# A change to a kernel

A Trainium2 kernel in raw Bass. Each change is traced through the code before it is run; then its result is given, and at the end why.

## The inputs

From the reference program:

~~~python
D_MODEL = 1024
BATCH = 1
SEQ = 256
DEPTH = 2
CTX_LEN = 256
GRID_W = 64
EPS = 1e-6
A_WIDTH = D_MODEL // 4
A_HEADS = 4
A_HEAD_DIM = A_WIDTH // A_HEADS
CHUNK = 128
B_WIDTH = D_MODEL // 2
B_HEADS = 4
B_V_DIM = B_WIDTH // B_HEADS
B_QK_DIM = B_V_DIM // 2
ROPE_AXIS_DIM = B_QK_DIM // 2
ROPE_THETA = 10000.0
Q_BLOCK = 128
C_WIDTH = D_MODEL // 4
C_CONV = 31
MIX_WIDTH = A_WIDTH + B_WIDTH + C_WIDTH
QK_COLS = B_HEADS * 2 * B_QK_DIM
COL_A = 0
COL_Q = COL_A + 2 * A_WIDTH
COL_K = COL_Q + QK_COLS
COL_V = COL_K + QK_COLS
COL_C = COL_V + B_WIDTH
IN_COLS = COL_C + 2 * C_WIDTH
D_FF = ((8 * D_MODEL // 3 + 127) // 128) * 128
FFN_CONV = 3
F32 = jnp.float32
CHUNK_2 = 64
HEAD_DIM = 64
ROT_DIM = HEAD_DIM // 4
ROPE_THETA_2 = 500000.0
N_HEADS_A = 6
N_HEADS_B = 5
N_HEADS_C = 5
WIDTH_A = N_HEADS_A * HEAD_DIM
WIDTH_B = N_HEADS_B * HEAD_DIM
WIDTH_C = N_HEADS_C * HEAD_DIM
MIX_WIDTH_2 = WIDTH_A + WIDTH_B + WIDTH_C
IDX_HEADS = 8
IDX_DIM = 64
TOPK_MAX = 256
def setup_inputs(seed=0):
    out = dict(first_inputs(seed))
    for name, value in second_inputs(seed + 1).items():
        if name != "x":
            out[name + "_2"] = value
    return out
def setup_inputs(seed=0):
    import zlib
    import numpy as np
    out = dict(_drawn_inputs(seed))
    spreads = {}
    factors = {'ln_v_g': 3.315,
     'ln_v_b': 7.24,
     'b_s': 7.297,
     'q_norm_g': 5.54,
     'k_norm_g': 5.204,
     'conv_b': 8.0,
     'ln_c_g': 4.159,
     'ln_c_b': 8.0,
     'ffn_conv_b': 4.86,
     'ada_b_2': 5.612,
     'norm1_g_2': 5.146,
     'rel_bias_2': 4.992,
     'norm2_g_2': 3.903}
    for name, (base, spread) in spreads.items():
        noise = np.random.default_rng([zlib.crc32(name.encode()), seed]).standard_normal(out[name].shape)
        drawn = base * np.exp(spread * noise) if base else spread * noise
        out[name] = __import__('jax').numpy.asarray(drawn.astype(out[name].dtype))
    for name, factor in factors.items():
        out[name] = (out[name] * factor).astype(out[name].dtype)
    return out
~~~

## The kernel

This version passes the check below. Parts that the changes do not touch are left out, as marked.

~~~python
import math
import numpy as np
import concourse.bass as bass
from concourse import mybir
from concourse.alu_op_type import AluOpType as ALU
F32 = mybir.dt.float32
F32R = mybir.dt.float32r
I32 = mybir.dt.int32
ACT = mybir.ActivationFunctionType
AX = mybir.AxisListType.X
P = 128
D = 1024
KT = D // P
T = 256
TT = T // P
EPS = 1e-6
DEPTH = 2
FF = 2816
HT = FF // P
# ... lines 20 to 25 left out
GROUP = KT * P
FCHUNK = 2 * GROUP
DOWN_K = HT // 2
DOWN_KS = (0, 6, DOWN_K)
MODCHUNK = 2048
# ... lines 31 to 48 left out
B2_CHUNKS = 37
# ... lines 50 to 58 left out
class Token:
    def __init__(self, sem, count, loops):
        self.sem, self.count, self.loops = sem, count, loops
class Sem:
    def __init__(self, prog, name):
        self.prog, self.name, self.h, self.count = prog, name, prog.nc.alloc_semaphore(name), 0
        prog.sems.append(self)
    def add(self, n):
        self.count += n
        return Token(self, self.count, tuple(self.prog.loops))
    def now(self):
        return self.add(0)
# ... lines 71 to 74 left out
COLUMN_GROUPS = ((0, 2 * P, 0, KT), (P, 2 * P, 0, KT))
def value_groups(k0):
    return tuple((n * GROUP, 512, k0 + 2 * n, 2) for n in range(2))
class Loop:
    def __init__(self, number, turns):
        self.number, self.turns, self.it, self.open = number, turns, None, True
class Prog:
# ... lines 82 to 84 left out
    def value(self, token, turns_back=0):
        v = token.count
        for loop in token.loops:
            k = self.plan.per_turn.get((token.sem.name, loop.number), 0)
# ... lines 89 to 93 left out
        if turns_back:
            k = self.plan.per_turn.get((token.sem.name, self.loops[-1].number), 0)
            v = v - turns_back * k
        return v
    def loop(self, turns, body):
        loop = Loop(self.n_loops, turns)
        self.n_loops += 1
        start = [s.count for s in self.sems]
# ... lines 102 to 106 left out
        loop.open = False
# ... lines 108 to 112 left out
class Engine:
    CREDIT = 2048
    def __init__(self, prog, name, e):
        self.prog, self.e, self.sem, self.seen = prog, e, Sem(prog, "steps_" + name), {}
        e.sem_inc(self.sem.h, self.CREDIT)
        self.sem.count = self.CREDIT
    def wait(self, *tokens):
        for t in tokens:
            key = (t.sem.name, t.loops)
            if t.loops == tuple(self.prog.loops) and self.seen.get(key, 0) >= t.count:
                continue
            self.e.wait_ge(t.sem.h, self.prog.value(t))
            if t.loops == tuple(self.prog.loops):
                self.seen[key] = t.count
    def did(self, instruction):
        instruction.then_inc(self.sem.h, 1)
        return self.sem.add(1)
    def dma(self, out, in_, sem):
        self.e.dma_start(out, in_).then_inc(sem.h, 16)
        return sem.add(16)
class Slot:
    def __init__(self, prog, name, ap, free=()):
        self.prog, self.name, self.ap, self.free, self.home = prog, name, ap, list(free), ()
        self.turns, self.held = None, False
    def claim(self, engine):
        engine.wait(*self.free)
        if self.prog.loops and self.home != tuple(self.prog.loops):
            for t in self.prog.plan.released.get((self.prog.loops[-1].number, self.name), []):
                sem = next(s for s in self.prog.sems if s.name == t[0])
                token = Token(sem, t[1], tuple(self.prog.loops))
                engine.e.wait_ge(sem.h, self.prog.value(token, turns_back=1))
        return self.ap
    def release(self, *tokens):
        self.free, self.home = list(tokens), tuple(self.prog.loops)
        if self.held:
            self.held = False
            self.turns.idle.append(self)
        if self.prog.loops and not self.prog.final:
            self.prog.plan.released[(self.prog.loops[-1].number, self.name)] = [
                (t.sem.name, t.count) for t in tokens]
class Turns:
    def __init__(self, slots):
        self.slots, self.idle = slots, list(slots)
        for s in slots:
            s.turns = self
    def only(self, n):
        aside = self.idle[n:]
        self.idle = self.idle[:n]
        return aside
    def back(self, aside):
        self.idle += aside
    def next(self):
        s = self.idle.pop(0)
        s.held = True
        return s
def interleave(*tasks, beside=()):
    for _ in together(*tasks):
        for b in beside:
            next(b, None)
# ... lines 172 to 178 left out
def abreast(width, tasks):
    waiting, running = list(tasks), []
    while waiting or running:
        while waiting and len(running) < width:
            running.append(waiting.pop(0))
# ... lines 184 to 187 left out
def quickened(task, every):
    for n, _ in enumerate(task):
        if n % every:
            yield
def slowly(task, steps):
    for _ in task:
        for _ in range(steps):
            yield
def in_turn(*tasks):
    for t in tasks:
        yield from t
def build(nc, a, plan, final):
    g = Prog(nc, plan, final)
    PE, ACTE, V, POOL, SP = (Engine(g, n, e) for n, e in (
        ("pe", nc.tensor), ("act", nc.scalar), ("dve", nc.vector), ("pool", nc.gpsimd), ("sp", nc.sync)))
    A = ACTE
# ... lines 204 to 215 left out
    modring = Turns([Slot(g, f"modring{i}", sb(f"modring{i}", MODCHUNK)) for i in range(2)])
    modring_r = rounded("modring1", MODCHUNK)
    mod_full = [Sem(g, f"mod_weights_landed{i}") for i in range(2)]
    param_full = [Sem(g, f"params_landed{i}") for i in range(2)]
    setup_full = Sem(g, "setup_landed")
# ... lines 221 to 231 left out
    params_r = rounded("params1", 2 * GROUP)
# ... lines 233 to 264 left out
    def btile(w, rhs, col, width=512, m=P, kts=KT, n=T, ready=None, pause=KT):
        bank = banks.next()
        bank.claim(PE)
        for k in range(kts):
            if ready is not None:
                PE.wait(ready[k])
# ... lines 271 to 276 left out
        bank = banks.next()
# ... lines 278 to 285 left out
    class Quarters:
        def __init__(self, his):
            self.his, self.waiting, self.landed, self.split_up = Turns(his), [], {}, []
            self.todo, self.unsplit, self.later = [], [], None
            self.ahead = len(his) - 1
            slots = []
# ... lines 292 to 302 left out
        def load(self, src, width, groups):
# ... lines 304 to 306 left out
            to = self.waiting if self.later is None else self.later
# ... lines 308 to 313 left out
        def split(self):
            slot, last, at, stride, k0, nk = self.waiting.pop(0)
            wide = min(stride, GROUP // nk) if nk < KT else P
            def view(ap):
                if wide == stride:
                    return ap[:, at:at + nk * stride].rearrange("p (k m) -> p k m", k=nk)
                return ap[:, :].rearrange("p (k m) -> p k m", k=nk)[:, :, at:at + wide]
            hs = self.his.next()
            hs.claim(A)
            A.wait(self.landed[slot])
            hi = hs.ap[:, 0:nk * wide].rearrange("p (k m) -> p k m", k=nk)
            t = A.did(nc.scalar.activation(hi, view(slot.ap), ACT.Copy))
            V.wait(t)
            nc.vector.tensor_tensor(view(slot.rounded), view(slot.ap), hi.bitcast(F32),
                                    ALU.subtract).then_inc(lo_made.h, 1)
            self.split_up.append([slot, last, hs, hi, view(slot.rounded), k0, nk, lo_made.add(1)])
        def carried(self):
            here = tuple(g.loops)
            for slot in self.landed:
                sem = quarter_full[self.ring.slots.index(slot)]
                self.landed[slot] = Token(sem, sem.count, here)
# ... lines 335 to 337 left out
        def values(self, outs, h_hi, h_lo, last_group):
            while self.waiting and len(self.split_up) <= self.ahead:
                self.split()
            slot, last, hs, hi, lo, k0, nk, made = self.split_up.pop(0)
            PE.wait(made)
            for k in range(nk):
                for w, z in ((hi, h_hi), (hi, h_lo), (lo, h_hi)):
                    for bank, tok, c in outs:
                        start = k0 == 0 and k == 0 and w is hi and z is h_hi
                        stop = last_group and k == nk - 1 and w is lo
                        if tok is None:
                            i = nc.tensor.matmul(bank.ap[:, 0:T], w[:, k, c], z[:, k0 + k, :], start=start, stop=stop)
                        else:
                            i = nc.tensor.matmul(bank.ap[:, 0:c.stop], z[:, k0 + k, tok], w[:, k, c],
                                                 start=start, stop=stop)
                    yield
            t = PE.did(i)
            hs.release(t)
            if last:
                slot.release(t)
                self.refill()
            return t
        def products(self, bank, rhs_hi, rhs_lo, n, start, stop, ready=None, pause=3):
            def split_later():
                while self.waiting and len(self.split_up) < self.ahead + early:
# ... lines 363 to 365 left out
            slot, last, hs, hi, lo, k0, nk, made = self.split_up.pop(0)
            PE.wait(made)
            for k in range(nk):
# ... lines 369 to 371 left out
                if ready is not None:
                    PE.wait(ready[k0 + k])
# ... lines 374 to 385 left out
        def close(self):
            for s in probs_t.slots:
                s.free = [PE.sem.now()]
# ... lines 389 to 408 left out
    def mod_tasks(chunks):
        sums = []
        for j, vectors in chunks:
            for k in mod_over_k(j, vectors):
                if isinstance(k, tuple):
                    sums.append(k)
                    break
                if k == KT - 2:
                    while sums and sum(len(s[1]) for s in sums) + len(vectors) > 2:
                        mod_over_partitions(*sums.pop(0))
                yield
        for s in sums:
            for _ in range(5):
                yield
            mod_over_partitions(*s)
    def mod_over_k(j, vectors):
# ... lines 425 to 427 left out
        last = [None] * len(vectors)
        for ac in accs:
            ac.claim(V)
        for k in range(KT):
            for v, cv in enumerate(vectors):
                w = slot.ap[:, k * 256:(k + 1) * 256]
                if k == 0:
                    last[v] = V.did(nc.vector.tensor_scalar(accs[v].ap[:], w, cv[:, k:k + 1], None, ALU.mult))
                else:
                    V.wait(last[v])
                    last[v] = V.did(nc.vector.scalar_tensor_tensor(
# ... lines 439 to 441 left out
        slot.release(last[-1])
        yield j, accs, last
    def mod_over_partitions(j, accs, last):
        mod_bank.claim(PE)
        for v, ac in enumerate(accs):
            PE.wait(last[v])
# ... lines 448 to 453 left out
    def mod_direct(j):
        slot, landed = load_mod_chunk(j)
        PE.wait(landed, t_c)
        mod_bank.claim(PE)
        both = c_cols[:, 0:2 * KT].rearrange("p (v k) -> p k v", v=2)
        for t in range(2):
            for k in range(KT):
                i = nc.tensor.matmul(mod_bank.ap[:, 0:4].rearrange("p (v t) -> p t v", t=2)[:, t, :],
                                     slot.ap[:, k * 256 + t * P:k * 256 + (t + 1) * P], both[:, k, :],
                                     start=k == 0, stop=k == KT - 1)
            yield
        t_sum = PE.did(i)
        slot.release(t_sum)
        mod_out(j, 2, t_sum)
    lat_c, ctx_c, c2 = (c_cols[:, v * KT:(v + 1) * KT] for v in range(3))
    def mod(layer, which, k, v):
        t = layer * NT2 + which * KT + k
        return mods[:, t, v:v + 1]
    def rstd_of(bank, token, n, scale, tmp=None):
        s = tmp or tmps.next()
        s.claim(A)
        A.wait(token)
        t = A.did(nc.scalar.activation(s.ap[:, 0:n], bank.ap[:, 0:n], ACT.Sqrt, bias=eps, scale=scale))
        bank.release(t)
        V.wait(t)
        return s, V.did(nc.vector.reciprocal(s.ap[:, 0:n], s.ap[:, 0:n]))
    def sum_squares(src, tiles, n, sum_matrix=None, after=()):
        bank = banks.next()
        bank.claim(PE)
        for k in range(tiles):
            sq = tmps.next()
            sq.claim(A)
            A.wait(*after)
            t = A.did(nc.scalar.activation(sq.ap[:, 0:n], src(k), ACT.Square))
            PE.wait(t)
            t = PE.did(nc.tensor.matmul(bank.ap[:, 0:n], sum_matrix if sum_matrix is not None else ones,
                                        sq.ap[:, 0:n], start=k == 0, stop=k == tiles - 1))
            sq.release(t)
        return bank, t
    sqacc = arena[:, ARENA - 2 * T:ARENA]
    def add_squares(k, n, t_x, first=False):
        V.wait(t_x)
        xs = x[:, bass.ds(k, 1), 0:n].rearrange("p a n -> p (a n)")
        if first:
# ... lines 498 to 505 left out
    def x_rstd(n, t_sq):
        scratch = cols.next()
        scratch.claim(A)
        scratch.release(A.did(nc.scalar.activation(scratch.ap[:, 0:1], eps, ACT.Sqrt)))
        bank = banks.next()
        bank.claim(PE)
        PE.wait(t_sq)
        t = PE.did(nc.tensor.matmul(bank.ap[:, 0:n], ones, sqacc[:, 0:n], start=True, stop=True))
        return rstd_of(bank, t, n, 1.0 / D)
    def norm_modulated(layer, norm_g, scale_v, shift_v, n, rs, t_r, parts=None):
# ... lines 516 to 518 left out
        for v in range(n // T):
            base = layer * NT2 + scale_v * KT
            t_a = V.did(nc.vector.scalar_tensor_tensor(
                acoef[:, v, :], mods[:, base:base + KT, v], 1.0, norm_g, ALU.add, ALU.mult))
        V.wait(t_a, t_r)
        h_slot.claim(V)
        ready = []
        if parts:
            hi, lo = parts
            late = []
            def low_part():
# ... lines 530 to 534 left out
                if seg.stop == n:
                    ready.append(t_lo)
            for k in range(KT):
                for v in range(n // T):
                    seg = slice(v * T, (v + 1) * T)
                    tmp, shift = tmps.next(), mod(layer, shift_v, k, v)
                    tmp.claim(V)
                    t = V.did(nc.vector.scalar_tensor_tensor(
                        tmp.ap[:, 0:T], x[:, k, seg], acoef[:, v, k:k + 1], rs.ap[:, seg], ALU.mult, ALU.mult))
                    A.wait(t)
                    t_hi = A.did(nc.scalar.activation(hi[:, k, seg], tmp.ap[:, 0:T], ACT.Identity, bias=shift))
                    late.append((k, seg, tmp, shift, t_hi))
# ... lines 547 to 549 left out
            rs.release(t)
            acoef_slot.release(t)
            return ready
        for k in range(KT):
            for v in range(n // T):
                seg = slice(v * T, (v + 1) * T)
                t = V.did(nc.vector.scalar_tensor_tensor(
                    h[:, k, seg], x[:, k, seg], acoef[:, v, k:k + 1], rs.ap[:, seg], ALU.mult, ALU.mult))
                A.wait(t)
                t_h = A.did(nc.scalar.activation(h[:, k, seg], h[:, k, seg], ACT.Identity,
                                                 bias=mod(layer, shift_v, k, v)))
            ready.append(t_h)
        rs.release(t)
        acoef_slot.release(t)
        return ready
# ... lines 565 to 572 left out
    def project_residual(layer, which, n, src, ready, late=None):
        V.wait(mods_done[0])
        for c in range(2):
            slot, landed = next_chunk()
            PE.wait(landed)
            for i in range(4):
                k = c * 4 + i
                bank, t_pe = yield from btile(slot.ap, src, i * P, n=n, ready=ready)
                t = residual(bank, t_pe, k, lambda v: mod(layer, which, k, v), n)
                t = add_squares(k, n, t, first=k == 0)
# ... lines 583 to 587 left out
    hid = arena[:, 0:HT * 2 * T].rearrange("p (k n) -> p k n", k=HT)
    def gate_value_chunk(j):
        return a["w_ffn"][bass.ds(j, 1)].rearrange("a p n -> p (a n)")
    def down_chunk(j):
        return a["w_downh"][bass.ds(j, 1)].rearrange("a p n -> p (a n)")
    def ffn_parts(n):
        each = len(probs_t.slots) // 2
        his = [Slot(g, f"hi{i}", probs_r[i], [t for s in probs_t.slots[i * each:(i + 1) * each] for t in s.free])
               for i in range(2)]
        if n == 2 * T:
            return (h_r, mix_r), his
        his += [Slot(g, f"hi{i}", mix_r.rearrange("p k n -> p (k n)")[:, (i - 2) * GROUP:(i - 1) * GROUP])
                for i in (2, 3)]
        return (h_r[:, :, 0:T], h_r[:, :, T:2 * T]), his
    def feed_forward(layer, par, n, ready, parts, quarters, mods_beside, mods_down, following=()):
        arena_slot.claim(V)
        V.wait(mods_done[0])
        h_hi, h_lo = parts
        aside, accs_aside = banks.only(4), acc.only(3)
        per_turn, turns = 4, (HT - 2) // 4 - 1
        first, first_down = layer * HT, (layer - 1) * 2 * KT
        tokens, before = {}, [None]
        def finish(tile, gate, value, t_gate, t_value):
# ... lines 611 to 613 left out
            if par is None:
                t_act = A.did(nc.scalar.activation(act.ap[:, 0:n], gate.ap[:, 0:n], ACT.Silu))
                gate.release(t_act)
            else:
                def tap(d):
                    return par[:, bass.ds(tile * 3 + (C1["fw"] + d), 1)]
                t_act = A.did(nc.scalar.activation(
                    act.ap[:, 0:n], gate.ap[:, 0:n], ACT.Identity,
                    bias=par[:, bass.ds(tile + C1["fb"], 1)], scale=tap(1)))
# ... lines 623 to 649 left out
            POOL.wait(t_hi)
            tokens["hid"] = POOL.did(nc.gpsimd.tensor_tensor(hid_lo, act.ap[:, 0:T], hid_hi.bitcast(F32), ALU.subtract))
            act.release(tokens["hid"])
            yield
        def tile_task(tile, load, ready=None):
            got = {}
            def products():
                for name, r in (("gate", ready), ("value", None)):
                    bank = banks.next()
                    bank.claim(PE)
                    got["t_" + name] = yield from quarters.products(bank, h_hi, h_lo, n, True, True, r,
# ... lines 661 to 670 left out
        def loads_next(j):
            return lambda: quarters.load(gate_value_chunk(j), FCHUNK, COLUMN_GROUPS)
        def load_down(j):
            quarters.load(down_chunk(j), DOWN_K * P,
                          [(k0 * P, P, k0, k1 - k0) for k0, k1 in zip(DOWN_KS, DOWN_KS[1:])])
        interleave(in_turn(tile_task(0, loads_next(first + 4), ready), last_finish()), mods_beside("first", 0))
        def body(it):
            held = quarters.carried()
            interleave(in_turn(*[tile_task(it * per_turn + (1 + i), loads_next(it * per_turn + (first + 5 + i)))
                                 for i in range(per_turn)], last_finish()), mods_beside("loop", it))
            assert held == [e[2] for e in quarters.split_up]
        g.loop(turns, body)
        done_tiles = 1 + turns * per_turn
        def load_after(tile):
            if tile + 4 < HT:
                return loads_next(first + tile + 4)
            if n == T:
                return lambda: load_down(first_down + tile + 4 - HT)
            return lambda: None
        interleave(in_turn(*[tile_task(tile, load_after(tile)) for tile in range(done_tiles, HT)], last_finish()),
                   mods_beside("last", 0))
# ... lines 692 to 694 left out
        if n == 2 * T:
            mix_slot.release(tokens["pe"])
            quarters.close()
        t_zero = V.did(nc.vector.memset(sqacc[:, 0:n], 0.0))
        V.wait(t_zero)
        def add_to_x(tile, bank, t):
            t = residual(bank, t, tile,
                         lambda v: mods[:, bass.ds(tile + (layer * NT2 + 5 * KT), 1), v], n)
            tokens["sq"] = add_squares(tile, n, t)
        def down_tile(tile):
            slot, landed = load_chunk(width=HT * P, src=a["w_down"][bass.ds(tile, 1)]
                                      .rearrange("a p n -> p (a n)"))
            PE.wait(landed)
            bank, t = yield from btile(slot.ap, hid, 0, width=P, kts=HT, n=n, pause=1)
# ... lines 709 to 712 left out
        def split_down_tile(tile, load):
            bank = banks.next()
            bank.claim(PE)
            for half in range(2):
                for part in range(2):
                    t = yield from quarters.products(
# ... lines 719 to 725 left out
        if n == T:
            PE.wait(tokens["hid"])
            def down_body(it):
                held = quarters.carried()
                for i in range(2):
                    interleave(split_down_tile(it * 2 + i, lambda half: load_down(
                        it * 4 + (first_down + 4 + 2 * i + half))))
                assert held == [e[2] for e in quarters.split_up]
            g.loop(KT // 2 - 1, down_body)
            if layer == 1:
                quarters.later = []
            quarters.todo = list(following)
            for tile in range(KT - 2, KT):
                interleave(split_down_tile(tile, lambda half: None))
            if layer == 1:
                quarters.close()
            mix_slot.release(tokens["pe"])
        else:
            PE.wait(tokens["hid"])
            def down_body(it):
                interleave(in_turn(down_tile(it * 2), down_tile(it * 2 + 1)), mods_down(it))
            g.loop(KT // 2, down_body)
        arena_slot.release(tokens["pe"], tokens["sq"])
        return tokens["sq"]
    class FeedForwardStart:
        def __init__(self, layer, n):
            self.layer, self.n = layer, n
        def load(self, chunks):
            for c in chunks:
                self.quarters.load(gate_value_chunk(self.layer * HT + c), FCHUNK, COLUMN_GROUPS)
        def early(self):
            self.parts, his = ffn_parts(self.n)
            self.quarters = Quarters(his)
            self.load((0, 1))
            for _ in range(2):
                self.quarters.split()
        def rest(self):
            self.quarters.refresh()
            self.load((2, 3))
            if self.n == T:
                for s in self.quarters.his.slots[2:]:
                    s.free = mix_slot.free
            else:
                V.wait(*mix_slot.free)
                A.wait(*mix_slot.free)
            return self.parts, self.quarters
    par_slots = [Slot(g, "params0", params[0]), Slot(g, "params1", params[1])]
    def load_params(layer):
        slot = par_slots[layer % 2 if layer < 2 else 0]
        slot.claim(POOL)
        if layer < 2:
            return POOL.dma(slot.ap[:, 0:N1], a["p1"][layer], param_full[layer % 2])
        return POOL.dma(slot.ap[:, 0:N2], a["p2"][layer - 2], param_full[0])
    def rope(src, t_src, rot, cos, sin, out, wait_steps=0):
        for _ in range(wait_steps):
            yield
        bank = banks.next()
# ... lines 783 to 787 left out
        tc.claim(POOL)
        POOL.wait(t_src)
        t_c = POOL.did(nc.gpsimd.tensor_tensor(tc.ap[:, 0:T], src, cos, ALU.mult))
# ... lines 791 to 800 left out
    def tiles_then(jobs, last=None):
        before = last
# ... lines 803 to 827 left out
    def first_layer(layer, par_full, rs, t_r, spare):
        last = layer == DEPTH - 1
        nq = T if last else 2 * T
        groups = nq // T
        lam_init = 0.8 - 0.6 * math.exp(-0.3 * layer)
        par = params[layer % 2]
        def pc(name, n, off=0):
            return par[:, C1[name] + off:C1[name] + off + n]
        for e in (PE, A, V, POOL):
            e.wait(par_full)
        ready = norm_modulated(layer, pc("norm1", KT), 1, 0, 2 * T, rs, t_r)
# ... lines 839 to 853 left out
        lam_neg = sb(f"lam_neg{layer}", 2)
# ... lines 855 to 857 left out
        for e in (A, V, POOL):
# ... lines 859 to 861 left out
        def conv_inputs():
# ... lines 863 to 866 left out
            for i in range(2):
                gb, t_gb = yield from btile(slot.ap, h, (2 + i) * P, n=nq, ready=ready)
                ab, t_ab = yield from btile(slot.ap, h, i * P, n=nq)
# ... lines 870 to 872 left out
                t_sg = A.did(nc.scalar.activation(sg.ap[:, 0:nq], gb.ap[:, 0:nq], ACT.Sigmoid))
                gb.release(t_sg)
                V.wait(t_sg, t_ab)
                done["cin"] = V.did(nc.vector.tensor_tensor(
                    cpad[:, i, 0:groups, HALO:HALO + T], ab.ap[:, 0:nq].rearrange("p (g t) -> p g t", t=T),
                    sg.ap[:, 0:nq].rearrange("p (g t) -> p g t", t=T), ALU.mult))
# ... lines 879 to 882 left out
        def convolution():
            ys, ts = [], [None, None]
            for i in range(2):
                y = tmps.next()
                y.claim(V)
                ys.append(y)
            V.wait(done["cin"])
            for d in range(TAPS):
                for i in range(2):
                    y3 = ys[i].ap[:, 0:nq].rearrange("p (g t) -> p g t", t=T)
                    if d == 0:
                        ts[i] = V.did(nc.vector.tensor_scalar(y3, cpad[:, i, 0:groups, 0:T], pc("conv_w", 1, i * TAPS),
                                                              pc("conv_b", 1, i), ALU.mult, ALU.add))
                    else:
                        V.wait(ts[i])
                        ts[i] = V.did(nc.vector.scalar_tensor_tensor(
                            y3, cpad[:, i, 0:groups, d:d + T], pc("conv_w", 1, i * TAPS + d), y3, ALU.mult, ALU.add))
# ... lines 900 to 903 left out
            for i in range(2):
                ins = nc.tensor.matmul(bank.ap[:, 0:nq], ones, ys[i].ap[:, 0:nq], start=i == 0, stop=i == 1)
# ... lines 906 to 908 left out
            for i in range(2):
                t = V.did(nc.vector.scalar_tensor_tensor(ys[i].ap[:, 0:nq], bank.ap[:, 0:nq], -1.0 / 256,
                                                         ys[i].ap[:, 0:nq], ALU.mult, ALU.add))
            bank.release(t)
            yield
            bank, t = sum_squares(lambda k: ys[k].ap[:, 0:nq], 2, nq, after=[t])
            yield
            rs, t_rs = rstd_of(bank, t, nq, 1.0 / 256)
            yield
            for i in range(2):
                V.wait(t_rs)
                t = V.did(nc.vector.tensor_tensor(ys[i].ap[:, 0:nq], ys[i].ap[:, 0:nq], rs.ap[:, 0:nq], ALU.mult))
                A.wait(t)
                done["yc"] = A.did(nc.scalar.activation(mix[:, 6 + i, 0:nq], ys[i].ap[:, 0:nq], ACT.Silu,
                                                        bias=pc("lnc_b", 1, i), scale=pc("lnc_g", 1, i)))
                ys[i].release(done["yc"])
            rs.release(t)
            yield
        def qk_finish(bank, t_pe, name, hd, out, gain, n):
# ... lines 928 to 932 left out
            t_sq = A.did(nc.scalar.activation(sq.ap[:, 0:n], bank.ap[:, 0:n], ACT.Square))
            bank.release(t_sq)
# ... lines 935 to 937 left out
            PE.wait(t_sq)
            t_ss = PE.did(nc.tensor.matmul(ss.ap[:, 0:n], half, sq.ap[:, 0:n], start=True, stop=True))
            yield
            rs, t_rs = rstd_of(ss, t_ss, n, 1.0 / QK1, tmp=sq)
            V.wait(t_raw, t_rs)
            t_n = V.did(nc.vector.scalar_tensor_tensor(
                raw.ap[:, 0:T], raw.ap[:, 0:T], gain, rs.ap[:, 0:T], ALU.mult, ALU.mult))
            t_c = t_n
            if n > T:
                t_c = V.did(nc.vector.scalar_tensor_tensor(
                    out[:, hd, T:n], raw.ap[:, T:n], gain, rs.ap[:, T:n], ALU.mult, ALU.mult))
            rs.release(t_c)
# ... lines 950 to 971 left out
        def gmlp():
            slot, landed = next_chunk()
            PE.wait(landed)
            for i in range(2):
                bank, t_pe = yield from btile(slot.ap, h, i * P, n=nq, pause=2)
                A.wait(t_pe)
                t_u = A.did(nc.scalar.activation(u[:, i, 0:nq], bank.ap[:, 0:nq], ACT.Gelu_apprx_tanh))
                bank.release(t_u)
                yield
            for tt in range(nq // P):
# ... lines 982 to 989 left out
            stats = [cols.next() for _ in range(nq // P)]
# ... lines 991 to 1011 left out
            for tt in range(nq // P):
# ... lines 1013 to 1015 left out
            for tt in range(nq // P):
# ... lines 1017 to 1019 left out
            for i in range(2):
                bank = banks.next()
                bank.claim(PE)
                for j in range(2):
                    hd = 2 * i + j
                    for tt in range(nq // P):
# ... lines 1026 to 1032 left out
                for tt in range(nq // P):
# ... lines 1034 to 1037 left out
                done["ya"] = V.did(nc.vector.tensor_tensor(mix[:, i, 0:nq], gated.ap[:, 0:nq], u[:, i, 0:nq], ALU.mult))
                gated.release(done["ya"])
                yield
        def diff_head(hd, qtiles, k0, nk):
# ... lines 1042 to 1044 left out
            for i, qt in enumerate(qtiles):
# ... lines 1046 to 1049 left out
                for m in range(2):
                    s = banks.next()
                    s.claim(PE)
                    t_s = PE.did(nc.tensor.matmul(s.ap[:, 0:nk], qT[64 * m:64 * m + 64, hd, qt * P:(qt + 1) * P],
                                                  kT[64 * m:64 * m + 64, hd, k0:k0 + nk], start=True, stop=True))
                    sm.append((s, t_s))
# ... lines 1056 to 1063 left out
                for m, (s, _) in enumerate(sm):
# ... lines 1065 to 1069 left out
                    pm.append(p)
# ... lines 1071 to 1098 left out
            for kt in range(nkt):
                ins = nc.tensor.matmul(o.ap[:, 0:T], vtok[:, k0 // P + kt, hd * V1:(hd + 1) * V1],
# ... lines 1101 to 1109 left out
        def sub_norm(hd):
            m = mix[:, 2 + hd, 0:nq]
            bank, t = sum_squares(lambda k: m, 1, nq, after=[done["o", hd]])
            yield
            rs, t = rstd_of(bank, t, nq, 1.0 / V1)
            yield
            V.wait(t)
            done["yb", hd] = V.did(nc.vector.scalar_tensor_tensor(m, m, lam_neg[:, 1:2], rs.ap[:, 0:nq],
                                                                  ALU.mult, ALU.mult))
            rs.release(done["yb", hd])
            yield
        interleave(conv_inputs(), beside=[spare])
        def projections():
            for name, out, gain, n in (("k", kT, pc("kg", 1), 2 * T), ("q", qT, pc("qg", 1), nq)):
                yield from in_chunk(lambda w: [
                    (btile(w, h, hd * P, n=n, pause=2, ready=ready),
# ... lines 1126 to 1128 left out
        interleave(tiles_then(projections()), convolution(), beside=[spare])
        units = []
        for hd in range(H1):
            units.append(diff_head(hd, (0, 1), 0, 2 * T))
            if not last:
                units.append(diff_head(hd, (2, 3), T, T))
        interleave(abreast(2, units), gmlp(), beside=[spare])
        interleave(abreast(2, [sub_norm(hd) for hd in range(H1)]), beside=[spare])
        ffn_start = FeedForwardStart(layer, nq)
        outs = [done["ya"], done["ya"], *(done["yb", hd] for hd in range(H1)), done["yc"], done["yc"]]
        got = {}
        def out_task():
            got["r"] = yield from project_residual(layer, 2, nq, mix, outs, ffn_start.early)
        interleave(out_task(), spare)
        t_sq, t_pe = got["r"]
        mix_slot.release(t_pe)
        arena_slot.release(t_pe, done["yc"], t_sq)
        parts, quarters = ffn_start.rest()
        rs, t_r = x_rstd(nq, t_sq)
        ready = norm_modulated(layer, pc("norm2", KT), 4, 3, nq, rs, t_r, parts)
        return nq, par, ready, parts, quarters
    def finished(task):
        while True:
            try:
                next(task)
            except StopIteration as e:
# ... lines 1155 to 1196 stand in the diff
    turns_f.claim(V)
    V.wait(t)
    t = V.did(nc.vector.tensor_copy(ang.ap[:, 0:T], pos_i[:]))
    V.wait(t)
    t_ang = V.did(nc.vector.tensor_scalar(ang.ap[:, 0:T], ang.ap[:, 0:T], C("inv", 1), None, ALU.mult))
    parts, rest = [], 2 * math.pi
    for bits in (8, 11, 11):
        e = 2.0 ** (math.floor(math.log2(rest)) - bits + 1)
        parts.append(math.floor(rest / e) * e)
        rest -= parts[-1]
    parts.append(rest)
    for table, shift in ((sin2, 0.0), (cos2, 0.25)):
        V.wait(t_ang)
        t = V.did(nc.vector.tensor_scalar(turns_f.ap[:, 0:T], ang.ap[:, 0:T], 1 / (2 * math.pi), shift, ALU.mult, ALU.add))
        V.wait(t)
        t = V.did(nc.vector.tensor_copy(turns_i[:], turns_f.ap[:, 0:T]))
        V.wait(t)
        t = V.did(nc.vector.tensor_copy(turns_f.ap[:, 0:T], turns_i[:]))
        V.wait(t)
        t = V.did(nc.vector.tensor_copy(table[:], ang.ap[:, 0:T]))
        for part in parts:
            V.wait(t)
            t = V.did(nc.vector.scalar_tensor_tensor(table[:], turns_f.ap[:, 0:T], -part, table[:], ALU.mult, ALU.add))
        V.wait(t)
        t = V.did(nc.vector.tensor_scalar(table[:], table[:], shift * 2 * math.pi, math.pi, ALU.add, ALU.min))
        V.wait(t)
        t = V.did(nc.vector.tensor_scalar(table[:], table[:], -math.pi, None, ALU.max))
        A.wait(t)
        t_tab = A.did(nc.scalar.activation(table[:], table[:], ACT.Sin))
    ang.release(t)
# ... lines 1227 to 1232 stand in the diff
    qiT, at = carve(0, 4, T)
    kiT, at = carve(at, T)
    v2, at = carve(at, TT, VW)
    gates, at = carve(at, 3 * KT, T)
    idx, at = carve(at, TT, T)
    work, at = carve(at, TT, T)
    wi, at = carve(at, TT, IDX_H)
    cmask, at = carve(at, NHC, 3 * P)
    fcum, at = carve(at, T)
    fcol, at = carve(at, TT, NHC)
    assert at <= ARENA, at
    for e in (A, V, POOL):
        e.wait(pe_now)
    def second_layer(layer, par_full, t_sq, following):
        par = params[0]
        def pc(name, n, off=0):
            return par[:, C2[name] + off:C2[name] + off + n]
        rel = pc("rel", NHB * T).rearrange("p (h n) -> p h n", h=NHB)
        for e in (PE, A, V, POOL):
            e.wait(par_full)
        t_rel = V.did(nc.vector.memset(rel[0:64, :, T - 64:T], MASKED))
        rs, t_r = x_rstd(T, t_sq)
        for e in (A, V, POOL):
# ... lines 1256 to 1258 left out
        ready = norm_modulated(layer, pc("norm1", KT), 1, 0, T, rs, t_r, (h_hi, h_lo))
        done = {}
        n5, nb = slice(0, NHC), NHB * HD
        def tile_product(ready=None):
            bank = banks.next()
            bank.claim(PE)
            return bank, (yield from quarters.products(bank, h_hi, h_lo, T, True, True, ready, pause=1))
# ... lines 1266 to 1291 left out
        def forget_gates():
# ... lines 1293 to 1321 left out
            for hd in range(NHC):
# ... lines 1323 to 1331 left out
                POOL.wait(t)
                for c0, n, base in ((0, P, 0), (P, T, P)):
                    done["cmask"] = POOL.did(nc.gpsimd.affine_select(
# ... lines 1335 to 1337 left out
        def index(qt):
# ... lines 1339 to 1364 left out
            for _ in range(TOPK // 8):
# ... lines 1366 to 1450 left out
                V.wait(t)
                c0 = qt * P
                t = V.did(nc.vector.tensor_tensor(out, lg.ap[:, 0:nk], cmask[:, hd, c0:c0 + nk], ALU.add))
                lg.release(t)
                return t
            return f
        places = {f"{n}{i}": (m[:, t0 + i, :]) for t0, b, c in ((0, "a", 3), (3, "b", 2), (5, "c", 2))
                  for i in range(c) for n, m in (("q" + b, qT2), ("k" + b, kT2))}
        places |= {"qbc4": qT2[:, 7, :], "kbc4": kT2[:, 7, :], "ki": kiT, **{f"qi{i}": qiT[:, i, :] for i in range(4)}}
        order = B2_ORDER
        def tile_jobs(names):
            for n in names:
                yield tile_product(), (rotated if n[1] in "ai" else placed)(order.index(n), places[n], n)
        def value_job(v0, n, name, extras=False):
            def product():
                outs = []
                for tok in (slice(0, P), slice(P, 2 * P), *([None] if extras else [])):
                    bank = banks.next()
# ... lines 1469 to 1476 stand in the diff
                V.wait(t_pe)
                for tt in range(TT):
                    done[name] = V.did(nc.vector.tensor_tensor(v2[:, tt, v0:v0 + n], used[tt].ap[:, 0:n], pc("bv", n, v0), ALU.add))
                    if extras:
                        t = V.did(nc.vector.tensor_tensor(wi[:, tt, :], used[tt].ap[:, n:n + IDX_H], pc("bwi", IDX_H), ALU.add))
                        V.wait(t)
                        done["wi"] = V.did(nc.vector.tensor_scalar(wi[:, tt, :], wi[:, tt, :], IDX_H ** -0.5 * HD ** -0.5,
                                                                   None, ALU.mult))
                    used[tt].release(V.sem.now())
                    yield
                if extras:
                    for _ in forget_start(used[2], t_pe):
                        yield
            return product(), finish
        def first_jobs():
            yield value_job(NHA * HD, nb, "vb", True)
            yield from tile_jobs(FIRST_TILES)
# ... lines 1494 to 1511 left out
        interleave(tiles_then(first_jobs()), beside=[forget_task])
        indexer = in_turn(index(0), index(1))
        interleave(tiles_then(other_jobs()), beside=[in_turn(forget_task, slowly(indexer, 3))])
        done["rel"] = t_rel
        bc_heads, a_heads = [], []
        for hd in range(NHB):
            tile, p0, q = (3 + hd // 2, 64 * (hd % 2), f"b{hd // 2}") if hd < 4 else (7, 0, "bc4")
            bc_heads.append(head(tile, p0, NHA * HD + hd * HD, scaled_plus(lambda qt, nk, hd=hd: rel[:, hd, T - nk:T]),
                                 ("q" + q, "k" + q, "rel", "vb")))
        for hd in range(NHC):
            tile, p0, q = (5 + hd // 2, 64 * (hd % 2), f"c{hd // 2}") if hd < 4 else (7, 64, "bc4")
            bc_heads.append(head(tile, p0, (NHA + NHB) * HD + hd * HD, forget(hd), ("q" + q, "k" + q, "cmask", "vc")))
        for hd in range(NHA):
            a_heads.append(head(hd // 2, 64 * (hd % 2), hd * HD, scaled_plus(lambda qt, nk: work[:, qt, 0:nk]),
                                (f"qa{hd // 2}", f"ka{hd // 2}", "sel", "va")))
        interleave(tiles_then(gate_jobs()), slowly(abreast(2, bc_heads), 2),
                   slowly(in_turn(indexer, abreast(2, a_heads)), 2))
        h_slot.release(PE.sem.now())
# ... lines 1530 to 1537 left out
        def low_part():
# ... lines 1539 to 1542 left out
            y_ready.append(t_lo)
        for c in range(4):
            slot = quarters.unsplit.pop(0)
            PE.wait(quarters.landed[slot])
            for i in range(2):
                j = c * 2 + i
                parts = []
                for br, kts in enumerate((((0, 0, P), (1, 0, P), (2, 0, P)), ((3, 0, P), (4, 0, P), (7, 0, 64)),
# ... lines 1551 to 1562 left out
                    parts.append(m)
                V.wait(t)
                for other in parts[1:]:
                    t = V.did(nc.vector.tensor_tensor(parts[0].ap[:, 0:T], parts[0].ap[:, 0:T], other.ap[:, 0:T], ALU.add))
# ... lines 1567 to 1569 left out
                late.append((j, parts[0], A.did(nc.scalar.activation(h_hi[:, j, :], parts[0].ap[:, 0:T], ACT.Copy))))
# ... lines 1571 to 1573 left out
            quarters.refill()
# ... lines 1575 to 1577 left out
        def out_task():
            for k in range(KT):
                bank = banks.next()
                bank.claim(PE)
                t_pe = yield from quarters.products(bank, h_hi, h_lo, T, True, True, y_ready)
                t = residual(bank, t_pe, k, lambda v: mod(layer, 2, k, v), T)
                done["sq"] = add_squares(k, T, t, first=k == 0)
                done["out"] = t_pe
                yield
        interleave(out_task())
        h_slot.release(done["out"])
        arena_slot.release(done["out"], done["sq"])
        rs, t_r = x_rstd(T, done["sq"])
        ready = norm_modulated(layer, pc("norm2", KT), 4, 3, T, rs, t_r, (h_hi, h_lo))
        par_slots[0].release(PE.sem.now(), A.sem.now(), V.sem.now(), POOL.sem.now())
        par_next = load_params(3) if layer == 2 else None
        return feed_forward(layer, None, T, ready, (h_hi, h_lo), quarters, none, none, following), par_next
    tmps = Turns([Slot(g, f"half{2 * i + j}", s.ap[:, j * T:(j + 1) * T], s.free)
                  for i, s in enumerate(tmps.slots) for j in range(2)])
    probs_t = Turns([Slot(g, f"half_probsT{2 * i + j}", s.ap[:, 2 * j:2 * j + 2, :], s.free)
                     for i, s in enumerate(probs_t.slots) for j in range(2)])
    t_sq, par_full = second_layer(2, par_tok[2], t_sq, projection_chunks(3))
    t_sq, _ = second_layer(3, par_full, t_sq, ())
    rs, t_rs = x_rstd(T, t_sq)
    V.wait(t_rs)
    h_slot.claim(V)
    for k in range(KT):
        t = V.did(nc.vector.scalar_tensor_tensor(h[:, k, 0:T], x[:, k, 0:T], const[:, CC["final"] + k:CC["final"] + k + 1],
                                                 rs.ap[:, 0:T], ALU.mult, ALU.mult))
        SP.wait(t)
        t_out = SP.dma(a["out"][:, k, :], h[:, k, 0:T], out_full)
    SP.wait(t_out)
# ... lines 1610 to 1617 left out
def lay_out(i):
# ... lines 1619 to 1625 left out
    def add_feed_forward(gate, value, w_down, split_down):
        ffn.extend(k_major(np.concatenate([gate[:, c:c + P], value[:, c:c + P]], 1)) for c in range(0, FF, P))
        tiles = [k_major(w_down[:, c:c + P]) for c in range(0, D, P)]
# ... lines 1629 to 1647 left out
    def take(w, cols, n=512):
        out = np.zeros((D, n), f32)
        out[:, :len(cols)] = w[:, cols]
        return k_major(out)
    def halves(w):
        return [w[:, :FCHUNK], w[:, FCHUNK:]]
    n1, n2, n3 = len(FIRST_TILES), len(MORE_TILES), len(LAST_TILES)
    for l in range(DEPTH):
# ... lines 1656 to 1664 left out
        second += column_chunks([tiles[-1]] + [r(ga + c, P) for c in range(0, 3 * D, P)])
        wb = i["w_branch_2"][l][rows]
        second += [k_major(wb[:, c:c + 2 * P]) for c in range(0, D, 2 * P)]
        second += [k_major(i["w_out_2"][l][:, c:c + 2 * P]) for c in range(0, D, 2 * P)]
        wf = i["w_ffn_in_2"][l]
        add_feed_forward(wf[:, :FF], wf[:, FF:], i["w_ffn_out_2"][l], True)
    mod = [k_major(w[l][:, c:c + 256]) for w in (i["w_mod"], i["ada_w_2"]) for l in range(DEPTH)
           for c in range(0, 6 * D, 256)]
# ... lines 1673 to 1676 left out
    for l in range(DEPTH):
# ... lines 1678 to 1686 left out
        put(q, C1, "fw", i["ffn_conv_w"][l].reshape(3, HT, P).transpose(2, 1, 0).reshape(P, -1))
# ... lines 1688 to 1700 left out
        put(q, C2, "bgate", by_column(b[ga:ga + 3 * D]))
# ... lines 1702 to 1738 left out
    return {
        "w_main": np.stack(main), "w_second": np.stack(second), "w_down": np.stack(down), "w_ffn": np.stack(ffn), "w_downh": np.stack(downh), "w_mod": np.stack(mod), "p1": p1, "p2": p2,
        "const": const, "x": tokens(i["x"]), "ctx": tokens(i["ctx"]),
        "pos": np.ascontiguousarray(np.broadcast_to(i["positions_2"].astype(np.int32), (P, T))),
    }
def kernel(**inputs):
# ... lines 1745 to 1756 left out
    return np.ascontiguousarray(out.transpose(1, 0, 2).reshape(D, T).T)[None]
~~~

## The check

Each version is built for the chip and then run in the instruction-level simulator with its race detector on. The run must end, and the outputs must be finite and agree with the reference within bounds. A version can fail by a data race, a semaphore race, a deadlock, NaN or inf, wrong values, a read of memory that it has not written, or a refusal by the build. The simulator fills memory that was never written with NaN and refuses most reads of bytes that still belong to an earlier tile.

## Change 1, to the kernel above

~~~diff
--- before.py
+++ after.py
@@ -1155,42 +1155,8 @@
                 return e.value
     def none(*_):
         return iter(())
-    interleave(in_turn(*[mod_direct(j) for j in range(0, 8, 2)]),
-               mod_tasks((j, [lat_c, ctx_c]) for j in range(1, 8, 2)))
-    par_tok = [load_params(0), load_params(1)]
-    bank, t = sum_squares(lambda k: x[:, k, :], KT, 2 * T)
-    rs, t_r = rstd_of(bank, t, 2 * T, 1.0 / D)
-    spare = mod_tasks((j, [lat_c, ctx_c]) for j in range(8, 24))
-    nq, par, ready, parts, quarters = first_layer(0, par_tok[0], rs, t_r, spare)
-    def beside_first(place, turn):
-        j, n = {"first": (48, 2), "loop": (turn * 6 + 50, 6), "last": (74, 8)}[place]
-        return mod_tasks((j + m, [c2]) for m in range(n))
-    def beside_down(turn):
-        return quickened(mod_tasks([((turn * 2 + (24 + n), [lat_c, ctx_c]) if m == 0 else
-                                     (turn * 4 + (31 + 2 * n + m), [lat_c])) for n in range(2) for m in range(3)]), 3)
-    t_sq = feed_forward(0, par, nq, ready, parts, quarters, beside_first, beside_down)
-    par_slots[0].release(t_sq)
-    par_tok.append(load_params(2))
-    rs, t_r = x_rstd(nq, t_sq)
-    nq, par, ready, parts, quarters = first_layer(1, par_tok[1], rs, t_r, mod_tasks((j, [c2]) for j in range(82, 96)))
-    def projection_chunks(layer):
-        count = [0]
-        def chunks(n, groups):
-            for _ in range(n):
-                i = (layer - 2) * B2_CHUNKS + count[0]
-                count[0] += 1
-                yield a["w_second"][i], FCHUNK, groups
-        values = lambda: [c for k0 in (0, 4) for c in chunks(1, value_groups(k0))]
-        return [*values(), *chunks(6, COLUMN_GROUPS), *values(), *chunks(4, COLUMN_GROUPS), *values(),
-                *chunks(12, COLUMN_GROUPS), *chunks(1, COLUMN_GROUPS[:1]), *chunks(4, ()), *chunks(4, COLUMN_GROUPS),
-                *((gate_value_chunk(layer * HT + c), FCHUNK, COLUMN_GROUPS) for c in range(4))]
-    t_sq = feed_forward(1, par, nq, ready, parts, quarters, none, none, projection_chunks(2))
-    pe_now = PE.sem.now()
-    quarters.his = Turns([Slot(g, f"hi_b{i}", (modring_r, params_r)[i // 2][:, i % 2 * GROUP:(i % 2 + 1) * GROUP],
-                               [pe_now, V.sem.now(), A.sem.now(), POOL.sem.now()]) for i in range(4)])
-    quarters.waiting, quarters.later = quarters.later, None
     pos_i = nc.alloc_sbuf_tensor("sb_pos", [P, T], I32)
-    t = SP.dma(pos_i[:], a["pos"], setup_full)
+    t = SP.dma(pos_i[:], a["pos"], Sem(g, "positions_landed"))
     ang, turns_f = tmps.next(), tmps.next()
     turns_i = nc.alloc_sbuf_tensor("sb_turns", [P, T], I32)
     ang.claim(V)
@@ -1227,6 +1193,43 @@
     turns_f.release(t)
     for e in (V, POOL):
         e.wait(t_tab)
+    interleave(in_turn(*[mod_direct(j) for j in range(0, 8, 2)]),
+               mod_tasks((j, [lat_c, ctx_c]) for j in range(1, 8, 2)))
+    par_tok = [load_params(0), load_params(1)]
+    bank, t = sum_squares(lambda k: x[:, k, :], KT, 2 * T)
+    rs, t_r = rstd_of(bank, t, 2 * T, 1.0 / D)
+    spare = mod_tasks((j, [lat_c, ctx_c]) for j in range(8, 24))
+    nq, par, ready, parts, quarters = first_layer(0, par_tok[0], rs, t_r, spare)
+    def beside_first(place, turn):
+        j, n = {"first": (48, 2), "loop": (turn * 6 + 50, 6), "last": (74, 8)}[place]
+        return mod_tasks((j + m, [c2]) for m in range(n))
+    def beside_down(turn):
+        return quickened(mod_tasks([((turn * 2 + (24 + n), [lat_c, ctx_c]) if m == 0 else
+                                     (turn * 4 + (31 + 2 * n + m), [lat_c])) for n in range(2) for m in range(3)]), 3)
+    t_sq = feed_forward(0, par, nq, ready, parts, quarters, beside_first, beside_down)
+    par_slots[0].release(t_sq)
+    par_tok.append(load_params(2))
+    rs, t_r = x_rstd(nq, t_sq)
+    nq, par, ready, parts, quarters = first_layer(1, par_tok[1], rs, t_r, mod_tasks((j, [c2]) for j in range(82, 96)))
+    def projection_chunks(layer):
+        count = [0]
+        def chunks(n, groups):
+            for _ in range(n):
+                i = (layer - 2) * B2_CHUNKS + count[0]
+                count[0] += 1
+                yield a["w_second"][i], FCHUNK, groups
+        values = lambda: [c for k0 in (0, 4) for c in chunks(1, value_groups(k0))]
+        return [*values(), *chunks(6, COLUMN_GROUPS), *values(), *chunks(4, COLUMN_GROUPS), *values(),
+                *chunks(12, COLUMN_GROUPS), *chunks(1, COLUMN_GROUPS[:1]), *chunks(4, ()), *chunks(4, COLUMN_GROUPS),
+                *((gate_value_chunk(layer * HT + c), FCHUNK, COLUMN_GROUPS) for c in range(4))]
+    t_sq = feed_forward(1, par, nq, ready, parts, quarters, none, none, projection_chunks(2))
+    pe_now = PE.sem.now()
+    his_free = [modring.slots[1].free, [pe_now, V.sem.now(), A.sem.now(), POOL.sem.now()]]
+    quarters.his = Turns([Slot(g, f"hi_b{i}", (modring_r, params_r)[i // 2][:, i % 2 * GROUP:(i % 2 + 1) * GROUP],
+                               his_free[i // 2]) for i in range(4)])
+    quarters.waiting, quarters.later = quarters.later, None
+    for _ in range(2):
+        quarters.split()
     qT2 = mix[:, :, T:2 * T]
     kT2 = modring.slots[0].ap.rearrange("p (k n) -> p k n", k=KT)
     h_hi, h_lo = h_r[:, :, 0:T], h_r[:, :, T:2 * T]
@@ -1469,8 +1472,8 @@
                     bank.claim(PE)
                     more = IDX_H if extras else 0
                     outs.append((bank, tok, slice(0, n + more) if tok else slice(n + more, n + more + P)))
-                PE.wait(*ready)
                 for group in range(4):
+                    PE.wait(*ready[2 * group:2 * group + 2])
                     t = yield from quarters.values(outs, h_hi, h_lo, group == 3)
                 return [bank for bank, _, _ in outs], t
             def finish(used, t_pe):
~~~

### Trace

1. The diff, in order.
 - Hunk 1 takes out the mod, first-layer and feed-forward sequence at this place. It also moves the `pos` DMA from `setup_full` to a new `Sem` named `positions_landed`.
 - Hunk 2 puts the sequence back after the table code (`ang`, `turns_f`, `turns_i`, `sin2`, `cos2`). It gives `hi_b0` and `hi_b1` (in `modring1`) the free list of `modring.slots[1]`, and `hi_b2` and `hi_b3` (in `params1`) the four-engine list. It adds two `quarters.split()` calls.
 - Hunk 3 makes `value_job` wait on `ready[2*group:2*group+2]` inside the group loop.

2. Position semaphore. `SP.dma` adds 16 to the new semaphore, so the token is 16, and `V.wait(t)` requires 16. One DMA uses it, so nothing else can fill the count. The Trainium skill's DMA page says only the full 16 proves landing; 16 is what is awaited. `pos_i` is written before its first read by `tensor_copy`.

3. Does V read `C("inv", 1)` before the constants land? The old wait on the cumulative `setup_full` token counted every setup load; the new one counts only the `pos` load. The setup waits are in omitted lines. Just after this code, `sum_squares` has A read `x` with no printed wait, so a setup wait lies earlier at least for A. V's own wait cannot be seen. This stays a residual risk, not a shown fault.

4. Can the first layers overwrite `sin2` and `cos2`? Their allocation is omitted. The old code, right after layer 1, wrote `table[:]` after only `V.wait(t)` on V's own chain; `pe_now` was awaited later, before the arena views. The arena carving starts at 0 and names neither table. That fits separate storage. The last table write is the `Sin` on A, and V and POOL wait `t_tab`.

5. Temporaries. `ang` and `turns_f` pop two full-width slots and return in that same order, a rotation by two. V's last read of both precedes the released `t`. Later, `half` slots take `s.free` from whichever use was last. The column range 0:T fits a 2T slot.

6. Who touched `modring1` last? `mod_over_k` ends with `slot.release(last[-1])`; for j = 82 to 95 there is one vector `c2`, and its eight V operations are chained by `V.wait(last[v])`. PE reads of the ring happen only in `mod_direct`, for j = 0, 2, 4, 6. `mod_over_partitions` reads accumulators. The 14 last chunks are consumed by layer 1's `spare`, outside a loop, so the free token has loops `()`. A claiming on that V token is ordered after all reads, and V read after the chunk's DMA.

7. `params1`: layer 1 uses it through `par` until its feed-forward ends. The list of PE, V, A and POOL counts is taken after `feed_forward`, so every reader is counted.

8. The early splits. In layer 1, `quarters.later = []` comes before `todo = list(following)`, and loads go to `later`, which becomes `waiting` before the calls. First entries: (at 0, stride 512, k0 0, nk 2), then (at 1024, 512, 2, 2). For both, `wide = min(512, 1024//2) = 512`, so the view is 1024 columns, and `hi` takes 0:1024 of a GROUP-wide slot. The second ends at 2048 = FCHUNK. A waits the landing, V waits A before overwriting through `slot.rounded`, and `lo_made` goes up by one each.

9. Does `values` overrun the four slots? `ahead = 4 - 1 = 3`, since `ahead` was set from four slots at n = T. The first call finds 2 split and splits two more, k0 = 4 and 6, using `hi_b2` and `hi_b3`. It then pops k0 = 0. The second trip pops k0 = 2 after `hs.release(t)` returned a slot. Order is unchanged. A and V carry these splits before the norm; their waits are on landed DMAs and past work, so no cycle forms. No loop stands between, so the `held` assertions are not met.

10. Group waits. `value_groups(0)` gives k0 0, 2 and `value_groups(4)` gives 4, 6. Group 0 reads `z` tiles 0 and 1 and waits `ready[0:2]`; group 1 reads 2, 3; group 3 reads 6, 7 and waits `ready[6:8]`. With n = T, one token per k is appended, the low-part token, eight in all. `low_part` is partly omitted, but the split needs `hi` to form `lo`, and the old code used the same tokens for both.

11. Later tiles call `tile_product()` with no `ready`. `first_jobs` yields the `vb` value job first, and PE has waited all eight tokens by its group 3. The forget branch starts from `used[2]` in the finish. `start` is still true only at k0 = 0, k = 0, so the accumulation group is as before.

12. Forecast. No printed line breaks an order. The riskiest new access is A writing `hi_b0` over `modring1` without the PE, A and POOL counts; it is closed by `slot.release(last[-1])`. The unseen setup wait for V and the storage of the tables leave some doubt. A pass is expected.

Verdict before the run: it passes the check (chance of passing: 80 in 100).

### Result

The version passed the check.

## Why change 1 passed

A near version failed with a semaphore race:

~~~text
SemaphoreRace: Pool (I-121) waits for semaphore $116 setup_landed >= 48, which can be met by SP (I-63) (incremented it to 16), SP (I-64) (incremented it to 32), SP (I-65) (incremented it to 48) and also by SP (I-64) (incremented it to 32), SP (I-65) (incremented it to 48), SP (I-72) (incremented it to 64): on hardware the wait may pass after either.
~~~

From that version to this one:

~~~diff
--- before.py
+++ after.py
@@ -1157,5 +1157,5 @@
         return iter(())
     pos_i = nc.alloc_sbuf_tensor("sb_pos", [P, T], I32)
-    t = SP.dma(pos_i[:], a["pos"], setup_full)
+    t = SP.dma(pos_i[:], a["pos"], Sem(g, "positions_landed"))
     ang, turns_f = tmps.next(), tmps.next()
     turns_i = nc.alloc_sbuf_tensor("sb_turns", [P, T], I32)
~~~

The table code now comes before the first layers, so its `pos` DMA is issued close behind the setup loads. The line that keeps this right is `t = SP.dma(pos_i[:], a["pos"], Sem(g, "positions_landed"))`.

The near version differs only there, using `setup_full`. Its message shows Pool I-121 waiting for 48, which I-63, I-64 and I-65 can supply. I-64, I-65 and I-72 can also supply it, while I-63 has not landed. I-72 is most likely the `pos` load, though the message does not name its operand.

The rule comes from the message. The Trainium skill's DMA page supports it: DMAs in flight on one semaphore can fill each other's count, so a DMA that a wait does not count needs another semaphore, unless its increment is ordered after that wait or after the increments that the wait counts. The same fault could therefore let Pool go on before setup data has landed on a chip, which is not run.

With the new semaphore, `setup_full` no longer receives the `pos` increment, and the `pos` token is 16 from one DMA.

The kernel before the change also used `setup_full`, but issued the load after both first layers. Likely SP had by then waited on ring slots whose release depends on work behind the setup waits; those lines are left out.

The trace in hindsight. The forecast was right. Step 2 decided it: "One DMA uses it, so nothing else can fill the count". It checked only the new wait, and did not say that the earlier waits on `setup_full` at 48 were the ones endangered. Step 12 ranked the `modring1` reuse as riskiest, while the near version shows the semaphore choice was.

Steps 3, 4 and 10 rest on left-out lines, as they say; step 11 also relies on the unprinted body of `tiles_then`. The pass settles the doubts over the setup wait for V and the table storage in the simulator only.

To carry over. When a DMA is moved earlier, check every wait on its semaphore that may still be pending, on all engines, and not only the wait for that DMA; a shared count can be filled by the later load.
